# A change to a kernel

A Trainium2 kernel in Tile for eight cores. Each change is traced through the code before it is run; then its result is given, and at the end why.

## The inputs

From the reference program:

~~~python
D_MODEL = 1024
BATCH = 1
SEQ = 1024
DEPTH = 1
D_A = 2 * D_MODEL
CHUNK = 128
G_A = D_A // 128
N_HEADS_B = 8
HEAD_DIM_B = 128
D_B = N_HEADS_B * HEAD_DIM_B
PATTERNS = ((128, 1), (512, 4), (2048, 16))
N_SIDE = 64
BLK = 64
NEG = -1e30
EPS = 1e-6
SPLIT_WIDTHS = (D_A, D_A, D_A, D_B, D_B, D_B, D_B, D_MODEL, D_MODEL)
N_IN = sum(SPLIT_WIDTHS)
SPLIT_OFFS = tuple(int(o) for o in np.cumsum(SPLIT_WIDTHS)[:-1])
kernel_name = "hybrid_gmlp_dilated_attn_encoder"
_first_inputs = setup_float32
_narrow_inputs = setup_float32
_drawn_inputs = setup_float32
def setup_float32(seed: int = 0) -> dict:
    key = jax.random.key(0)
    ks = jax.random.split(key, 14)
    f32 = jnp.float32
    nrm = lambda k, shape, scale: jax.random.normal(k, shape, f32) * scale
    return {
        "x": jax.random.normal(ks[0], (BATCH, SEQ, D_MODEL), f32),
        "w_in": nrm(ks[1], (DEPTH, D_MODEL, N_IN), D_MODEL ** -0.5),
        "b_gate": nrm(ks[2], (DEPTH, 2 * D_MODEL), 0.02),
        "g_pre": 1.0 + nrm(ks[3], (DEPTH, D_MODEL), 0.02),
        "g_post": 1.0 + nrm(ks[4], (DEPTH, D_MODEL), 0.02),
        "sgu_ln_g": 1.0 + nrm(ks[5], (DEPTH, D_A), 0.02),
        "sgu_ln_b": nrm(ks[6], (DEPTH, D_A), 0.02),
        "w_spatial": nrm(ks[7], (DEPTH, G_A, CHUNK, CHUNK), CHUNK ** -0.5),
        "b_spatial": 1.0 + nrm(ks[8], (DEPTH, G_A, CHUNK), 0.1),
        "w_proj_a": nrm(ks[9], (DEPTH, D_A, D_MODEL), D_A ** -0.5),
        "w_proj_b": nrm(ks[10], (DEPTH, D_B, D_MODEL), D_B ** -0.5),
        "w_out": nrm(ks[11], (DEPTH, D_MODEL, D_MODEL), D_MODEL ** -0.5),
    }
def setup_float32(seed=0):
    import zlib
    import numpy as np
    out = dict(_first_inputs(seed))
    spreads = {}
    factors = {}
    for name, (base, spread) in spreads.items():
        noise = np.random.default_rng([zlib.crc32(name.encode()), seed]).standard_normal(out[name].shape)
        drawn = base * np.exp(spread * noise) if base else spread * noise
        out[name] = __import__('jax').numpy.asarray(drawn.astype(out[name].dtype))
    for name, factor in factors.items():
        out[name] = (out[name] * factor).astype(out[name].dtype)
    return out
def setup_float32(seed=0):
    out = dict(_narrow_inputs(seed))
    wider = {'b_gate': 11.25, 'g_post': 4.57, 'sgu_ln_g': 6.56, 'sgu_ln_b': 6.38}
    for name, times in wider.items():
        mean = out[name].mean()
        out[name] = (mean + times * (out[name] - mean)).astype(out[name].dtype)
    return out
def setup_float32(seed=0):
    import zlib
    import numpy as np
    out = dict(_drawn_inputs(seed))
    spreads = {}
    factors = {}
    for name, (base, spread) in spreads.items():
        noise = np.random.default_rng([zlib.crc32(name.encode()), seed]).standard_normal(out[name].shape)
        drawn = base * np.exp(spread * noise) if base else spread * noise
        out[name] = __import__('jax').numpy.asarray(drawn.astype(out[name].dtype))
    for name, factor in factors.items():
        out[name] = (out[name] * factor).astype(out[name].dtype)
    return out
def setup_inputs():
    return {k: jnp.asarray(v).astype(jnp.bfloat16) for k, v in setup_float32(0).items()}
~~~

## The kernel

This version passes the check below.

~~~python
import math
import numpy as np
import concourse.bass as bass
from concourse import mybir
from concourse.kernels.custom_comms.operand import DstId, remote_transfer
from concourse.libnrt import (
    PhysicalAddress,
    get_dma_mask_from_physical,
    logical_to_physical_core_id,
)
from concourse.kernels.custom_comms.mesh import (
    tile_mesh_allgather_device,
    tile_mesh_alltoall_device,
)
BF = mybir.dt.bfloat16
F32 = mybir.dt.float32
AF = mybir.ActivationFunctionType
OP = mybir.AluOpType
GROUPS = [list(range(8))]
D, S, NH = 1024, 1024, 8
DA = 2048
EPS = 1e-6
NTB = 480
TW = 3 * 256 + NTB
ET = mybir.EngineType
def input_shard_spec():
    a8 = ("core_a", "core_b", "hbm")
    return {
        "sgu_ln_g": (None, a8),
        "sgu_ln_b": (None, a8),
        "w_spatial": (None, a8, None, None),
        "b_spatial": (None, a8, None),
    }
def bias_tables():
    row = np.arange(128)
    tq = (4 * (row % 32) + row // 32)[:, None]
    w = np.arange(256)[None, :]
    d = np.abs(w - 64 - tq)
    n = np.abs(np.arange(NTB)[None, :] - 224 - (row % 32)[:, None])
    cnt = (n <= 64).astype(np.float64) + (n % 4 == 0)
    out = np.empty((NH, 128, TW), np.float32)
    for h in range(NH):
        slope = 2.0 ** (-8.0 * (h + 1) / NH)
        for v, ok in enumerate((w >= 64, w >= 0, w < 192)):
            out[h, :, 256 * v:256 * (v + 1)] = np.where((d <= 64) & ok, -slope * d, -1e30)
        out[h, :, 768:] = np.where(cnt > 0, -slope * 4 * n + np.log(np.maximum(cnt, 1)), -1e30)
    return out
def rank0_route(arm):
    rank = arm.logical % 8
    dst = logical_to_physical_core_id(arm.logical - rank, arm.node_id_4, trn_type="TRN2")
    pa = PhysicalAddress.from_phys(dst)
    return rank, pa.rid, pa.pnc, get_dma_mask_from_physical(arm.pa.phys, dst)
def kernel(tc, ins, outs):
    nc = tc.nc
    V, A, P, T, SP = nc.vector, nc.scalar, nc.gpsimd, nc.tensor, nc.sync
    x = ins["x"][0]
    w_in = ins["w_in"][0]
    out = outs[0][0]
    tabs = nc.inline_tensor(bias_tables(), name="attn_bias")
    ident = nc.inline_tensor(np.eye(128, dtype=np.float32), name="ident")
    pid = nc.partition_id()
    with (
        tc.sbuf_pool(name="c", bufs=1) as c,
        tc.sbuf_pool(name="w2", bufs=2) as w2,
        tc.sbuf_pool(name="w3", bufs=3) as w3,
        tc.psum_pool(name="mm", bufs=6) as pm,
        tc.psum_pool(name="ps", bufs=2) as pss,
        tc.manual_schedule(engines={ET.PE, ET.Activation, ET.DVE}),
    ):
        A.preload_act_table_set("natural_log_exp_and_others")
        idf = c.tile([128, 128], F32, name="idf")
        A.dma_start(idf[:], ident[:, :])
        xall = c.tile([128, 8, 1024], BF, name="xall", tag="xall")
        xs = [xall[:, b, :] for b in range(8)]
        wi = w_in.rearrange("(p k) n -> p k n", p=128)
        def wload(name, off, width, **kw):
            t = c.tile([128, 4, 2, width], BF, name=name, **kw)
            SP.dma_start(t[:].rearrange("p j e n -> p (j e) n"), wi[:, :, bass.ds(pid * width + off, width)])
            return t
        def xload(b):
            SP.dma_start(xs[b], x[128 * b:128 * (b + 1), :])
        xload(0)
        g_pre = c.tile([128, 1024], BF, name="g_pre", tag="gpost")
        SP.dma_start(g_pre[:], ins["g_pre"][0:1, :].broadcast_to([128, 1024]))
        xload(1)
        w_va = wload("w_va", DA, 256)
        for b in range(2, 8):
            xload(b)
        w_u = wload("w_u", 0, 256)
        w_qk = c.tile([128, 2, 4, 2, 128], BF, name="w_qk")
        w_vz = c.tile([128, 2, 4, 2, 128], BF, name="w_vz")
        w_q, w_k, w_vb, w_zb = w_qk[:, 0], w_qk[:, 1], w_vz[:, 0], w_vz[:, 1]
        def hload(t, o):
            SP.dma_start(t.rearrange("p j e n -> p (j e) n"), wi[:, :, bass.ds(pid * 128 + 3 * DA + 1024 * o, 128)])
        hload(w_k, 1)
        hload(w_q, 0)
        hload(w_vb, 2)
        bias = c.tile([128, TW], F32, name="bias")
        SP.dma_start(bias[:], tabs[bass.ds(pid, 1), :, :].rearrange("o p x -> (o p) x"))
        w_z = wload("w_z", 2 * DA, 256)
        hload(w_zb, 3)
        ws = c.tile([128, 2, 128], BF, name="ws")
        SP.dma_start(ws[:], ins["w_spatial"][0].rearrange("g p q -> p g q"))
        bs = c.tile([1, 2, 128], BF, name="bs")
        SP.dma_start(bs[:], ins["b_spatial"][0:1, :, :])
        lng = c.tile([128, 256], BF, name="lng")
        SP.dma_start(lng[:], ins["sgu_ln_g"][0:1, :].broadcast_to([128, 256]))
        lnb = c.tile([128, 256], BF, name="lnb")
        SP.dma_start(lnb[:], ins["sgu_ln_b"][0:1, :].broadcast_to([128, 256]))
        bg = c.tile([128, 16], BF, name="bg")
        SP.dma_start(bg[:], ins["b_gate"][0].rearrange("(m p) -> p m", p=128), allow_slow_non_contiguous=True)
        w_gs, wpa, wpbs, wos = [], [], [], []
        def late(lst, name, tag, shape, src):
            t = c.tile(shape, BF, name=name, tag=tag)
            A.dma_start(t[:], src)
            lst.append(t)
        def ld_g(i):
            o = 3 * DA + 4 * 1024 + 512 * i
            late(w_gs, f"w_g{i}", f"w_g{i}", [128, 8, 512], wi[:, :, o:o + 512])
        def ld_pa(i):
            late(wpa, f"wpa{i}", f"wpa{i}", [128, 4, 1024], ins["w_proj_a"][0].rearrange("(k p) n -> p k n", p=128)[:, 4 * i:4 * i + 4, :])
        def ld_pb(i):
            late(wpbs, f"wpb{i}", ["w_va", "w_u", "w_qk", "w_z"][i], [128, 2, 1024],
                 ins["w_proj_b"][0].rearrange("(k p) n -> p k n", p=128)[:, 2 * i:2 * i + 2, :])
        def ld_o(i):
            late(wos, f"wo{i}", f"w_g{i}", [128, 4, 1024], ins["w_out"][0].rearrange("(k p) n -> p k n", p=128)[:, 4 * i:4 * i + 4, :])
        xown = c.tile([128, 1024], BF, name="xown")
        SP.dma_start(xown[:], x[bass.ds(pid * 128, 128), :])
        zero = c.tile([128, 512], BF, name="zero")
        V.memset(zero[:], 0.0)
        epsc = c.tile([128, 1], F32, name="epsc")
        V.memset(epsc[:], EPS)
        lhalf = c.tile([128, 1], F32, name="lhalf")
        V.memset(lhalf[:], math.log(0.5))
        ones = c.tile([1, 128], BF, name="ones")
        V.memset(ones[:], 1.0)
        bgh = c.tile([128, 16], F32, name="bgh")
        P.tensor_scalar(bgh[:], bg[:], 0.5, None, OP.mult)
        idb = c.tile([128, 128], BF, name="idb")
        P.tensor_copy(idb[:], idf[:])
        pw = pm.tile([128, 512], F32, name="mm")
        for i in range(11):
            T.matmul(pw[:], zero[:, 0:128], zero[:], start=True, stop=True)
        xT = c.tile([128, 4, 1024, 2], BF, name="xT")
        xTf = xT[:].rearrange("p j t e -> p j (t e)").bitcast(F32)
        vg = c.tile([128, 8, 256], BF, name="vg")
        vb = c.tile([128, 8, 128], BF, name="vb")
        st = c.tile([128, 8, 2], F32, name="st")
        junk = c.tile([128, 1024], BF, name="junk", tag="ya")
        ss = c.tile([128, 8], F32, name="ss")
        rr = c.tile([128, 8], F32, name="rr")
        def rms(b):
            A.activation(junk[:], xs[b], AF.Square, accum_out=ss[:, b:b + 1])
            A.activation(rr[:, b:b + 1], ss[:, b:b + 1], AF.Ln, bias=epsc[:], scale=1.0 / D)
            A.activation(rr[:, b:b + 1], rr[:, b:b + 1], AF.Exp, scale=-0.5)
        xn, pt = {}, {}
        def gmul(b, eng):
            xn[b] = w3.tile([128, 1024], BF, name="xnp" if eng is P else "xnv")
            eng.tensor_tensor(xn[b][:], xs[b], g_pre[:], OP.mult)
        def xnorm(b):
            V.tensor_scalar(xn[b][:], xn[b][:], rr[:, b:b + 1], None, OP.mult)
        def trans(b):
            pt[b] = pss.tile([128, 4, 128], F32, name="big")
            for j in range(4):
                T.transpose(pt[b][:, j, :], xn[b][:].bitcast(F32).rearrange("t (p j) -> t j p", j=4)[:, j, :], idf[:])
        def evac(b, eng):
            o = xTf[:, :, 128 * b:128 * (b + 1)]
            if eng is V:
                V.tensor_copy(o, pt[b][:])
            else:
                A.copy(o, pt[b][:])
        pvs = {}
        def v_a(b):
            if b % 2 == 0:
                pvs[b // 2] = pm.tile([128, 2, 256], F32, name="mm")
            pv = pvs[b // 2][:, b % 2, :]
            for j in range(4):
                for e in range(2):
                    T.matmul(pv, xT[:, j, 128 * b:128 * (b + 1), e], w_va[:, j, e, :],
                             start=(b % 2 == 0 and j + e == 0), stop=(j + e == 4), skip_group_check=True)
        def v_out(i):
            A.activation(vg[:, 2 * i:2 * i + 2, :], pvs[i][:], AF.Gelu_apprx_tanh)
        def v_stat(b):
            s6 = w2.tile([128, 6], F32, name="s6")
            V.bn_stats(s6[:], vg[:, b, :])
            V.bn_aggr(st[:, b, :], s6[:])
        for b in range(8):
            rms(b)
        for b in (3, 5, 7):
            gmul(b, P)
        gmul(0, V)
        xnorm(0)
        trans(0)
        gmul(1, V)
        evac(0, V)
        xnorm(1)
        v_a(0)
        trans(1)
        gmul(2, V)
        evac(1, V)
        v_a(1)
        xnorm(2)
        for b in range(2, 8):
            trans(b)
            if b < 7:
                xnorm(b + 1)
            evac(b, V)
            if b in (2, 4):
                gmul(b + 2, V)
            if b >= 3:
                v_a(b - 1)
        v_a(7)
        for i in range(4):
            v_out(i)
            v_stat(2 * i)
            v_stat(2 * i + 1)
        m2 = c.tile([128, 8], F32, name="m2")
        V.tensor_tensor(m2[:], st[:, :, 0], st[:, :, 0], OP.mult)
        V.tensor_tensor(st[:, :, 1], st[:, :, 1], m2[:], OP.add)
        sta = c.tile([128, 8, 16], F32, name="sta")
        tile_mesh_allgather_device(
            tc, sta[:], st[:].rearrange("p b s -> p (b s)"), "R p f -> S p R f", replica_groups=GROUPS
        )
        xTo = c.tile([128, 4, 128, 2], BF, name="xTo")
        V.tensor_copy(
            xTo[:].rearrange("p j t e -> p j (t e)"),
            xT[:].rearrange("p j t e -> p j (t e)")[:, :, bass.ds(pid * 256, 256)],
        )
        def proj(w, m, h):
            p = pm.tile([128, 512], F32, name="mm")
            for j in range(4):
                for e in range(2):
                    T.matmul(
                        p[:], w[:, j, e, 128 * m:128 * (m + 1)], xT[:, j, 512 * h:512 * (h + 1), e],
                        start=(j + e == 0), stop=(j == 3 and e == 1),
                    )
            return p
        uz = c.tile([128, 2, 1024], BF, name="uz")
        zb = c.tile([128, 1024], BF, name="zb")
        for m in range(2):
            for h in range(2):
                p = proj(w_u, m, h)
                A.activation(uz[:, m, 512 * h:512 * (h + 1)], p[:], AF.Gelu_apprx_tanh)
                ld_g(2 * m + h)
        sum2 = c.tile([128, 16], F32, name="sum2")
        V.tensor_reduce(sum2[:], sta[:].rearrange("p r f -> p f r"), axis=mybir.AxisListType.X, op=OP.add)
        V.tensor_scalar(sum2[:], sum2[:], 0.125, None, OP.mult)
        mv = sum2[:].rearrange("p (b s) -> p b s", s=2)
        var = c.tile([128, 8], F32, name="var")
        V.tensor_tensor(var[:], mv[:, :, 0], mv[:, :, 0], OP.mult)
        V.tensor_tensor(var[:], mv[:, :, 1], var[:], OP.subtract)
        V.tensor_scalar(var[:], var[:], 0.0, EPS, OP.max, OP.add)
        A.preload_act_table_set("natural_log_exp_and_others")
        rstd = c.tile([128, 8], F32, name="rstd")
        A.activation(rstd[:], var[:], AF.Ln)
        A.activation(rstd[:], rstd[:], AF.Exp, scale=-0.5)
        for b in range(8):
            V.tensor_scalar(vg[:, b, :], vg[:, b, :], mv[:, b, 0:1], rstd[:, b:b + 1], OP.subtract, OP.mult)
        V.tensor_tensor(vg[:], vg[:], lng[:].unsqueeze(1).broadcast_to([128, 8, 256]), OP.mult)
        V.tensor_tensor(vg[:], vg[:], lnb[:].unsqueeze(1).broadcast_to([128, 8, 256]), OP.add)
        wsT = c.tile([128, 2, 128], BF, name="wsT")
        for g in range(2):
            p = pm.tile([128, 128], BF, name="mm")
            T.transpose(p[:], ws[:, g, :], idb[:])
            V.tensor_copy(wsT[:, g, :], p[:])
        qT = c.tile([128, 8, 4, 32], BF, name="qT")
        kT = c.tile([128, 1152], BF, name="kT")
        kc = c.tile([128, 4, 256], BF, name="kc")
        V.memset(kT[:, 0:64], 0.0)
        V.memset(kT[:, 1088:1152], 0.0)
        for h in range(2):
            p = proj(w_k, 0, h)
            A.copy(kT[:, 64 + 512 * h:64 + 512 * (h + 1)], p[:])
            V.tensor_copy(kc[:, :, 128 * h:128 * (h + 1)], p[:].rearrange("e (n r) -> e r n", r=4))
            ld_pa(h)
        for h in range(2):
            p = proj(w_q, 0, h)
            A.mul(qT[:, 4 * h:4 * h + 4, :, :], p[:].rearrange("e (b n r) -> e b r n", b=4, r=4), 128 ** -0.5)
            ld_pa(2 + h)
        A.preload_act_table_set("exp_and_others")
        PT = c.tile([128, 8, 4, 128], BF, name="PT", tag="xall")
        vbc = c.tile([128, 2, 4, 128], BF, name="vbc")
        vd = nc.dram_tensor("vd", [1024, 128], BF)
        mns, prs, ls, pss_ = {}, {}, {}, {}
        def scores(b):
            ps = pss_[b] = pss.tile([128, 512], F32, name="big")
            T.matmul(ps[:, 0:256], qT[:, b, :, :].rearrange("e r n -> e (r n)"), kT[:, 128 * b:128 * b + 256],
                     start=True, stop=True, skip_group_check=True)
            for r in range(4):
                T.matmul(ps[32 * r:32 * (r + 1), 256:512], qT[:, b, r, :], kc[:, r, :],
                         start=True, stop=True, skip_group_check=True, tile_position=(0, 32 * r))
        def smax(b):
            ps = pss_[b]
            sb = w2.tile([128, 512], F32, name="sb")
            mx = w2.tile([128, 2], F32, name="mx")
            v = 256 * (0 if b == 0 else 2 if b == 7 else 1)
            o = 768 + 224 - 32 * b
            V.tensor_tensor_reduce(sb[:, 0:256], ps[:, 0:256], bias[:, v:v + 256], -1.0, 3e38, OP.add, OP.min, mx[:, 0:1])
            V.tensor_tensor_reduce(sb[:, 256:512], ps[:, 256:512], bias[:, o:o + 256], -1.0, mx[:, 0:1], OP.add, OP.min, mx[:, 1:2])
            pr = prs[b] = w2.tile([128, 512], BF, name="pr")
            ls[b] = w2.tile([128, 1], F32, name="l")
            A.activation(pr[:], sb[:], AF.Exp, bias=mx[:, 1:2], scale=-1.0, accum_out=ls[b][:])
        dgs = {}
        def snorm(b):
            rl = w2.tile([128, 1], F32, name="rl")
            V.reciprocal(rl[:], ls[b][:])
            dgs[b] = w2.tile([128, 128], BF, name="dg")
            V.tensor_scalar(dgs[b][:], idb[:], rl[:], None, OP.mult)
        def ptrans(b):
            pt = pm.tile([128, 4, 128], F32, name="mm")
            for i in range(4):
                T.matmul(pt[:, i, :], prs[b][:, 128 * i:128 * (i + 1)], dgs[b][:], start=True, stop=True, skip_group_check=True)
            A.copy(PT[:, b, :, :], pt[:])
        def vb_half(h):
            p = pm.tile([128, 4, 128], F32, name="mm")
            for q in range(4):
                i = 4 * h + q
                for j in range(4):
                    for e in range(2):
                        kw = dict(start=(q + j + e == 0), stop=(j == 3 and e == 1), skip_group_check=True)
                        if i < 7:
                            T.matmul(p[:, q, :], xT[:, j, 64 + 128 * i:192 + 128 * i, e], w_vb[:, j, e, :], **kw)
                        else:
                            T.matmul(p[0:64, q, :], xT[:, j, 960:1024, e], w_vb[:, j, e, :], tile_position=(0, 0), **kw)
                            T.matmul(p[64:128, q, :], xT[:, j, 0:64, e], w_vb[:, j, e, :], tile_position=(0, 64), **kw)
            V.tensor_copy(vb[:, 4 * h:4 * h + 4, :], p[:])
        def z_step(m, h):
            hs = slice(512 * h, 512 * (h + 1))
            p = proj(w_z, m, h)
            th = w2.tile([128, 512], BF, name="th")
            A.activation(th[:], p[:], AF.Tanh, scale=0.5)
            def rest():
                zs = w2.tile([128, 512], BF, name="zs")
                V.scalar_tensor_tensor(zs[:], th[:], 1.0, p[:], OP.add, OP.mult)
                V.tensor_tensor(uz[:, m, hs], uz[:, m, hs], zs[:], OP.mult)
            return rest
        def zb_step(h):
            p = proj(w_zb, 0, h)
            th = w2.tile([128, 512], BF, name="th")
            A.activation(th[:], p[:], AF.Tanh, scale=0.5)
            return lambda: V.scalar_tensor_tensor(zb[:, 512 * h:512 * (h + 1)], th[:], 1.0, p[:], OP.add, OP.mult)
        gate = c.tile([128, 16, 128], BF, name="gate")
        def g_step(m4):
            p = pm.tile([128, 4, 128], F32, name="mm")
            for mm in range(4):
                for j in range(4):
                    for e in range(2):
                        T.matmul(p[:, mm, :], w_gs[m4][:, 2 * j + e, 128 * mm:128 * (mm + 1)], xTo[:, j, :, e],
                                 start=(j + e == 0), stop=(j == 3 and e == 1))
            for mm in range(4):
                m = 4 * m4 + mm
                A.activation(gate[:, m, :], p[:, mm, :], AF.Tanh, bias=bgh[:, m:m + 1], scale=0.5)
        ya = c.tile([128, 8, 2, 128], BF, name="ya")
        yaT = c.tile([128, 8, 2, 128], BF, name="yaT")
        def sgu():
            for g in range(2):
                for h in range(2):
                    p = pm.tile([128, 512], F32, name="mm")
                    T.matmul(p[:].rearrange("p (r t) -> p r t", r=4), ones[:], bs[:, g, :].unsqueeze(1).broadcast_to([1, 4, 128]), start=True, stop=False, skip_group_check=True)
                    for q in range(4):
                        b = 4 * h + q
                        T.matmul(p[:, 128 * q:128 * (q + 1)], vg[:, b, 128 * g:128 * (g + 1)], wsT[:, g, :],
                                 start=False, stop=(q == 3), skip_group_check=True)
                    V.scalar_tensor_tensor(
                        ya[:, 4 * h:4 * h + 4, g, :], p[:].rearrange("p (b t) -> p b t", b=4), 0.5,
                        uz[:, g, 512 * h:512 * (h + 1)].rearrange("p (b t) -> p b t", b=4), OP.mult, OP.mult,
                    )
            tile_mesh_alltoall_device(
                tc, yaT[:].rearrange("p r i t -> p r (i t)"), ya[:].rearrange("p r i t -> p r (i t)"), replica_groups=GROUPS
            )
        fill = [lambda: z_step(0, 0), lambda: z_step(0, 1), lambda: z_step(1, 0), lambda: z_step(1, 1),
                lambda: zb_step(0), lambda: zb_step(1), lambda: g_step(0), lambda: g_step(1)]
        vb_half(0)
        scores(0)
        scores(1)
        smax(0)
        vb_half(1)
        SP.dma_start(vd[64:960, :].rearrange("(i p) e -> p i e", p=128), vb[:, 0:7, :])
        SP.dma_start(vd[960:1024, :], vb[0:64, 7, :])
        SP.dma_start(vd[0:64, :], vb[64:128, 7, :])
        for i in range(2):
            SP.dma_start(vbc[:, i, :, :], vd[512 * i:512 * (i + 1), :].rearrange("(p r) e -> p r e", r=4))
        rest = None
        for b in range(8):
            snorm(b)
            if b < 7:
                smax(b + 1)
            if rest:
                rest()
            rest = fill[b]()
            ptrans(b)
            if b < 6:
                scores(b + 2)
            if b < 3:
                ld_pb(b)
            if b == 5:
                sgu()
        ld_pb(3)
        gpost = c.tile([128, 1024], BF, name="gpost")
        A.dma_start(gpost[:], ins["g_post"][0:1, :].broadcast_to([128, 1024]))
        g_step(2)
        yb = c.tile([128, 1024], BF, name="yb")
        for h in range(2):
            p = pm.tile([128, 4, 4, 32], F32, name="mm")
            for q in range(4):
                b = 4 * h + q
                for i in range(2):
                    T.matmul(p[:, q, :, :].rearrange("e r n -> e (r n)"), vb[:, (b - 1 + i) % 8, :], PT[:, b, i, :],
                             start=(q + i == 0), stop=False, skip_group_check=True)
            for r in range(4):
                for i in range(2):
                    T.matmul(p[:, :, r, :], vbc[:, i, r, :], PT[:, 4 * h:4 * h + 4, 2 + i, 32 * r:32 * (r + 1)],
                             start=False, stop=(r + i == 4), skip_group_check=True)
            for q in range(4):
                b = 4 * h + q
                tok = lambda t: t[:, 128 * b:128 * (b + 1)].rearrange("e (n r) -> e r n", r=4)
                V.scalar_tensor_tensor(tok(yb), p[:, q, :, :], 0.5, tok(zb), OP.mult, OP.mult)
        ybT = c.tile([128, 8, 128], BF, name="ybT")
        tile_mesh_alltoall_device(
            tc, ybT[:], yb[:].rearrange("p (r t) -> p r t", r=8), replica_groups=GROUPS
        )
        g_step(3)
        ld_o(0)
        ld_o(1)
        A.preload_act_table_set("natural_log_exp_and_others")
        mT = c.tile([128, 8, 128], BF, name="mT")
        ta = c.tile([128, 8, 128], F32, name="ta", tag="f4")
        for h in range(2):
            q = slice(4 * h, 4 * h + 4)
            psA = pm.tile([128, 4, 128], F32, name="mm")
            for m in range(4):
                o = 128 * (4 * h + m)
                for k in range(16):
                    T.matmul(psA[:, m, :], wpa[k // 4][:, k % 4, o:o + 128], yaT[:, k // 2, k % 2, :], start=(k == 0), stop=(k == 15))
            V.scalar_tensor_tensor(ta[:, q, :], gate[:, q, :], 1.0, psA[:], OP.add, OP.mult)
        for h in range(2):
            q = slice(4 * h, 4 * h + 4)
            psB = pm.tile([128, 4, 128], F32, name="mm")
            for m in range(4):
                o = 128 * (4 * h + m)
                for k in range(8):
                    T.matmul(psB[:, m, :], wpbs[k // 2][:, k % 2, o:o + 128], ybT[:, k, :], start=(k == 0), stop=(k == 7))
            tb = w2.tile([128, 4, 128], F32, name="tb", tag="sb")
            V.scalar_tensor_tensor(tb[:], gate[:, 8 + 4 * h:12 + 4 * h, :], 1.0, psB[:], OP.add, OP.mult)
            V.tensor_tensor(mT[:, q, :], ta[:, q, :], tb[:], OP.add)
        po = [pss.tile([128, 512], F32, name="big") for h in range(2)]
        junk3 = c.tile([128, 1024], BF, name="junk3", tag="ya")
        s2 = c.tile([128, 2], F32, name="s2")
        yg = c.tile([128, 1024], F32, name="yg", tag="f4")
        for kk in range(2):
            for h in range(2):
                for k in range(4 * kk, 4 * kk + 4):
                    T.matmul(po[h][:], mT[:, k, :], wos[k // 4][:, k % 4, 512 * h:512 * (h + 1)], start=(k == 0), stop=(k == 7))
        for h in range(2):
            hs = slice(512 * h, 512 * (h + 1))
            A.activation(junk3[:, hs], po[h][:], AF.Square, accum_out=s2[:, h:h + 1])
            V.tensor_tensor(yg[:, hs], po[h][:], gpost[:, hs], OP.mult)
        sq = c.tile([128, 1], F32, name="sq")
        V.tensor_tensor(sq[:], s2[:, 0:1], s2[:, 1:2], OP.add)
        A.activation(sq[:], sq[:], AF.Ln, bias=epsc[:], scale=0.25 / D)
        A.activation(sq[:], sq[:], AF.Exp, bias=lhalf[:], scale=-0.5)
        fin = c.tile([128, 1024], BF, name="fin")
        allo = c.tile([128, 8, 1024], BF, name="allo", tag="xall")
        for h in range(2):
            hs = slice(512 * h, 512 * (h + 1))
            V.scalar_tensor_tensor(fin[:, hs], yg[:, hs], sq[:], xown[:, hs], OP.mult, OP.add)
        with tc.collective(replica_groups=GROUPS, shared_outs=[allo[:]], sems=2) as cc:
            for arm in tc.SwitchCoreId([ET.Pool], n=256):
                rank, rid, pnc, mask = rank0_route(arm)
                if rank == 0:
                    cc.wait_entry_barrier(synchronizes=[allo[:]])
                    total = sum(
                        bin(get_dma_mask_from_physical(
                            logical_to_physical_core_id(arm.logical + r, arm.node_id_4, trn_type="TRN2"), arm.pa.phys
                        )).count("1")
                        for r in range(1, 8)
                    )
                    for h in range(2):
                        cc.wait_inc(cc.sems[h], total, acquire=[allo[:, 1:, 512 * h:512 * (h + 1)]])
                else:
                    for h in range(2):
                        hs = slice(512 * h, 512 * (h + 1))
                        cc.remote_dma_fused([
                            remote_transfer(
                                dst_ids=[DstId(rid=rid, pnc=pnc)], dma_engine_mask=mask, remote_sem=cc.sems[h].sem,
                                src=fin[:, hs], dst=allo[:, rank, hs],
                            )
                        ])
        SP.dma_start(out[0:128, :], fin[:])
        with tc.If(pid == 0):
            for h in range(2):
                hs = slice(512 * h, 512 * (h + 1))
                SP.dma_start(out.rearrange("(r p) f -> p r f", p=128)[:, 1:, hs], allo[:, 1:, hs])
~~~

## The check

Each version is built for the chip and then run in the instruction-level simulator with its race detector on. The run must end, and the outputs must be finite and agree with the reference within bounds. A version can fail by a data race, a semaphore race, a deadlock, NaN or inf, wrong values, a read of memory that it has not written, or a refusal by the build. The simulator fills memory that was never written with NaN and refuses most reads of bytes that still belong to an earlier tile. Tile gives a tile its slot at its first write; tiles of one tag take their slots in the order in which the code first writes them, while other ready work may be reordered; a deadlock over slots is found when the kernel is built.

## Change 1, to the kernel above

~~~diff
--- before.py
+++ after.py
@@ -57,6 +57,7 @@
     w_in = ins["w_in"][0]
     out = outs[0][0]
     tabs = nc.inline_tensor(bias_tables(), name="attn_bias")
+    pairs = nc.inline_tensor(np.tile(np.eye(64, dtype=np.float32), (2, 2)), name="pairs")
     ident = nc.inline_tensor(np.eye(128, dtype=np.float32), name="ident")
     pid = nc.partition_id()
     with (
@@ -65,7 +66,7 @@
         tc.sbuf_pool(name="w3", bufs=3) as w3,
         tc.psum_pool(name="mm", bufs=6) as pm,
         tc.psum_pool(name="ps", bufs=2) as pss,
-        tc.manual_schedule(engines={ET.PE, ET.Activation, ET.DVE}),
+        tc.manual_schedule(engines={ET.PE, ET.Activation, ET.DVE, ET.SP}),
     ):
         A.preload_act_table_set("natural_log_exp_and_others")
         idf = c.tile([128, 128], F32, name="idf")
@@ -80,7 +81,7 @@
         def xload(b):
             SP.dma_start(xs[b], x[128 * b:128 * (b + 1), :])
         xload(0)
-        g_pre = c.tile([128, 1024], BF, name="g_pre", tag="gpost")
+        g_pre = c.tile([128, 1024], BF, name="g_pre")
         SP.dma_start(g_pre[:], ins["g_pre"][0:1, :].broadcast_to([128, 1024]))
         xload(1)
         w_va = wload("w_va", DA, 256)
@@ -124,8 +125,12 @@
                  ins["w_proj_b"][0].rearrange("(k p) n -> p k n", p=128)[:, 2 * i:2 * i + 2, :])
         def ld_o(i):
             late(wos, f"wo{i}", f"w_g{i}", [128, 4, 1024], ins["w_out"][0].rearrange("(k p) n -> p k n", p=128)[:, 4 * i:4 * i + 4, :])
-        xown = c.tile([128, 1024], BF, name="xown")
-        SP.dma_start(xown[:], x[bass.ds(pid * 128, 128), :])
+        xown = c.tile([128, 2, 512], BF, name="xown")
+        xo = x[bass.ds(pid * 128, 128), :].rearrange("(c p) f -> p c f", c=2)
+        for h in range(2):
+            SP.dma_start(xown[64 * h:64 * (h + 1), :, :], xo[:, :, 512 * h:512 * (h + 1)])
+        pm2 = c.tile([128, 128], F32, name="pm2")
+        SP.dma_start(pm2[:], pairs[:, :])
         zero = c.tile([128, 512], BF, name="zero")
         V.memset(zero[:], 0.0)
         epsc = c.tile([128, 1], F32, name="epsc")
@@ -396,8 +401,11 @@
             if b == 5:
                 sgu()
         ld_pb(3)
-        gpost = c.tile([128, 1024], BF, name="gpost")
-        A.dma_start(gpost[:], ins["g_post"][0:1, :].broadcast_to([128, 1024]))
+        gpost = c.tile([128, 512], BF, name="gpost2")
+        for h in range(2):
+            A.dma_start(gpost[64 * h:64 * (h + 1), :], ins["g_post"][0:1, 512 * h:512 * (h + 1)].broadcast_to([64, 512]))
+        ld_o(0)
+        ld_o(1)
         g_step(2)
         yb = c.tile([128, 1024], BF, name="yb")
         for h in range(2):
@@ -419,51 +427,60 @@
         tile_mesh_alltoall_device(
             tc, ybT[:], yb[:].rearrange("p (r t) -> p r t", r=8), replica_groups=GROUPS
         )
+        mT = c.tile([128, 8, 128], BF, name="mT")
+        ta = c.tile([128, 2, 8, 64], F32, name="ta", tag="f4")
+        fin = c.tile([128, 2, 512], BF, name="fin")
+        yg = c.tile([128, 2, 512], F32, name="yg")
+        junk3 = c.tile([128, 512], BF, name="junk3", tag="ya")
+        s2 = c.tile([128, 2], F32, name="s2")
+        sq = c.tile([128, 2], F32, name="sq")
+        po = {}
+        def pa(ch):
+            ts = slice(64 * ch, 64 * (ch + 1))
+            psA = pm.tile([128, 8, 64], F32, name="mm")
+            for m in range(8):
+                for k in range(16):
+                    T.matmul(psA[:, m, :], wpa[k // 4][:, k % 4, 128 * m:128 * (m + 1)], yaT[:, k // 2, k % 2, ts],
+                             start=(k == 0), stop=(k == 15))
+            V.scalar_tensor_tensor(ta[:, ch, :, :], gate[:, 0:8, ts], 1.0, psA[:], OP.add, OP.mult)
+        def pb(ch):
+            ts = slice(64 * ch, 64 * (ch + 1))
+            for h in range(2):
+                psB = pm.tile([128, 4, 64], F32, name="mm")
+                q = slice(4 * h, 4 * h + 4)
+                for m in range(4):
+                    o = 128 * (4 * h + m)
+                    for k in range(8):
+                        T.matmul(psB[:, m, :], wpbs[k // 2][:, k % 2, o:o + 128], ybT[:, k, ts], start=(k == 0), stop=(k == 7))
+                tb = w2.tile([128, 4, 64], F32, name="tb")
+                V.scalar_tensor_tensor(tb[:], gate[:, 8 + 4 * h:12 + 4 * h, ts], 1.0, psB[:], OP.add, OP.mult)
+                V.tensor_tensor(mT[:, q, ts], ta[:, ch, q, :], tb[:], OP.add)
+        def wo(ch):
+            po[ch] = pss.tile([128, 512], F32, name="big")
+            for k in range(8):
+                for h in range(2):
+                    T.matmul(po[ch][64 * h:64 * (h + 1), :], mT[:, k, 64 * ch:64 * (ch + 1)],
+                             wos[k // 4][:, k % 4, 512 * h:512 * (h + 1)], start=(k == 0), stop=(k == 7),
+                             tile_position=(0, 64 * h), skip_group_check=True)
+            A.activation(junk3[:], po[ch][:], AF.Square, accum_out=s2[:, ch:ch + 1])
+            V.tensor_tensor(yg[:, ch, :], po[ch][:], gpost[:], OP.mult)
+        def norm(ch):
+            pq = pm.tile([128, 1], F32, name="mm")
+            T.matmul(pq[:], pm2[:], s2[:, ch:ch + 1], start=True, stop=True)
+            A.activation(sq[:, ch:ch + 1], pq[:], AF.Ln, bias=epsc[:], scale=0.25 / D)
+            A.activation(sq[:, ch:ch + 1], sq[:, ch:ch + 1], AF.Exp, bias=lhalf[:], scale=-0.5)
+            V.scalar_tensor_tensor(fin[:, ch, :], yg[:, ch, :], sq[:, ch:ch + 1], xown[:, ch, :], OP.mult, OP.add)
+        pa(0)
+        pb(0)
         g_step(3)
-        ld_o(0)
-        ld_o(1)
         A.preload_act_table_set("natural_log_exp_and_others")
-        mT = c.tile([128, 8, 128], BF, name="mT")
-        ta = c.tile([128, 8, 128], F32, name="ta", tag="f4")
-        for h in range(2):
-            q = slice(4 * h, 4 * h + 4)
-            psA = pm.tile([128, 4, 128], F32, name="mm")
-            for m in range(4):
-                o = 128 * (4 * h + m)
-                for k in range(16):
-                    T.matmul(psA[:, m, :], wpa[k // 4][:, k % 4, o:o + 128], yaT[:, k // 2, k % 2, :], start=(k == 0), stop=(k == 15))
-            V.scalar_tensor_tensor(ta[:, q, :], gate[:, q, :], 1.0, psA[:], OP.add, OP.mult)
-        for h in range(2):
-            q = slice(4 * h, 4 * h + 4)
-            psB = pm.tile([128, 4, 128], F32, name="mm")
-            for m in range(4):
-                o = 128 * (4 * h + m)
-                for k in range(8):
-                    T.matmul(psB[:, m, :], wpbs[k // 2][:, k % 2, o:o + 128], ybT[:, k, :], start=(k == 0), stop=(k == 7))
-            tb = w2.tile([128, 4, 128], F32, name="tb", tag="sb")
-            V.scalar_tensor_tensor(tb[:], gate[:, 8 + 4 * h:12 + 4 * h, :], 1.0, psB[:], OP.add, OP.mult)
-            V.tensor_tensor(mT[:, q, :], ta[:, q, :], tb[:], OP.add)
-        po = [pss.tile([128, 512], F32, name="big") for h in range(2)]
-        junk3 = c.tile([128, 1024], BF, name="junk3", tag="ya")
-        s2 = c.tile([128, 2], F32, name="s2")
-        yg = c.tile([128, 1024], F32, name="yg", tag="f4")
-        for kk in range(2):
-            for h in range(2):
-                for k in range(4 * kk, 4 * kk + 4):
-                    T.matmul(po[h][:], mT[:, k, :], wos[k // 4][:, k % 4, 512 * h:512 * (h + 1)], start=(k == 0), stop=(k == 7))
-        for h in range(2):
-            hs = slice(512 * h, 512 * (h + 1))
-            A.activation(junk3[:, hs], po[h][:], AF.Square, accum_out=s2[:, h:h + 1])
-            V.tensor_tensor(yg[:, hs], po[h][:], gpost[:, hs], OP.mult)
-        sq = c.tile([128, 1], F32, name="sq")
-        V.tensor_tensor(sq[:], s2[:, 0:1], s2[:, 1:2], OP.add)
-        A.activation(sq[:], sq[:], AF.Ln, bias=epsc[:], scale=0.25 / D)
-        A.activation(sq[:], sq[:], AF.Exp, bias=lhalf[:], scale=-0.5)
-        fin = c.tile([128, 1024], BF, name="fin")
-        allo = c.tile([128, 8, 1024], BF, name="allo", tag="xall")
-        for h in range(2):
-            hs = slice(512 * h, 512 * (h + 1))
-            V.scalar_tensor_tensor(fin[:, hs], yg[:, hs], sq[:], xown[:, hs], OP.mult, OP.add)
+        wo(0)
+        pa(1)
+        norm(0)
+        pb(1)
+        wo(1)
+        norm(1)
+        allo = c.tile([128, 2, 8, 512], BF, name="allo", tag="xall")
         with tc.collective(replica_groups=GROUPS, shared_outs=[allo[:]], sems=2) as cc:
             for arm in tc.SwitchCoreId([ET.Pool], n=256):
                 rank, rid, pnc, mask = rank0_route(arm)
@@ -475,19 +492,21 @@
                         )).count("1")
                         for r in range(1, 8)
                     )
-                    for h in range(2):
-                        cc.wait_inc(cc.sems[h], total, acquire=[allo[:, 1:, 512 * h:512 * (h + 1)]])
+                    for ch in range(2):
+                        cc.wait_inc(cc.sems[ch], total, acquire=[allo[:, ch, 1:, :]])
                 else:
-                    for h in range(2):
-                        hs = slice(512 * h, 512 * (h + 1))
+                    for ch in range(2):
                         cc.remote_dma_fused([
                             remote_transfer(
-                                dst_ids=[DstId(rid=rid, pnc=pnc)], dma_engine_mask=mask, remote_sem=cc.sems[h].sem,
-                                src=fin[:, hs], dst=allo[:, rank, hs],
+                                dst_ids=[DstId(rid=rid, pnc=pnc)], dma_engine_mask=mask, remote_sem=cc.sems[ch].sem,
+                                src=fin[:, ch, :], dst=allo[:, ch, rank, :],
                             )
                         ])
-        SP.dma_start(out[0:128, :], fin[:])
+        oview = out.rearrange("(r c p) f -> c p r f", c=2, p=64)
+        for ch in range(2):
+            for h in range(2):
+                SP.dma_start(oview[ch, :, 0, 512 * h:512 * (h + 1)], fin[64 * h:64 * (h + 1), ch, :])
         with tc.If(pid == 0):
-            for h in range(2):
-                hs = slice(512 * h, 512 * (h + 1))
-                SP.dma_start(out.rearrange("(r p) f -> p r f", p=128)[:, 1:, hs], allo[:, 1:, hs])
+            for ch in range(2):
+                for h in range(2):
+                    SP.dma_start(oview[ch, :, 1:, 512 * h:512 * (h + 1)], allo[64 * h:64 * (h + 1), ch, 1:, :])
~~~

### Trace

1. The diff in order.
 - `pairs`: a DRAM constant, 128x128 fp32, with 1.0 where row and column agree mod 64.
 - `manual_schedule` gains `ET.SP`, so SP's DMAs keep the written order.
 - `g_pre` gets its own tag; `gpost` becomes [128,512], named `gpost2`.
 - `xown` becomes [128,2,512], filled by two DMAs; `pm2` is new.
 - `ld_o(0)` and `ld_o(1)` move ahead of `g_step(2)`, on tags `w_g0` and `w_g1`.
 - The tail becomes `pa`, `pb`, `wo`, `norm` per 64-token chunk `ch`. `ta`, `yg`, `tb` and `fin` are reshaped, `yg` leaves tag `f4`, and `tb` leaves `sb`.
 - `g_step(3)` now stands after `pa(0)` and `pb(0)`.
 - `allo` becomes [128,2,8,512]. The collective's two semaphores count by chunk, and the output goes through `oview`.

2. Layout of `xown`. With `xo` as `(c p) f -> p c f`, c=2, partition p of half h holds tokens p and 64+p, columns 512h to 512h+511. `fin[64h+p, ch]` therefore means token 64ch+p, columns 512h onward. `wo(ch)` writes `po[ch][64*h:64*(h+1), :]` from `mT[:, k, 64ch:64ch+64]` and the `512*h` columns of `wos`, which matches. `gpost[64h:64h+64]` holds `g_post` columns from 512h, which also matches. `oview` with `(r c p) f -> c p r f` puts token 128r+64c+p at [c,p,r], agreeing with `fin` and `allo`. The layouts are consistent.

3. PSUM. `psA` is 8*64*4 = 2048 bytes, one bank; `psB` is 1024; `pq` is tiny. Per m, `pa` runs a whole group (k=0 start to k=15) before the next m starts, so a start clearing the bank's bits harms no open group. `wo` interleaves h=0 and h=1 with starts at k=0 on partitions 0-63 and 64-127. The Trainium skill's PSUM page states that a start clears bits only over the quadrants written, and quadrants 0-1 and 2-3 are disjoint. `tile_position=(0, 64*h)` agrees with the output's start partition. `pm2` and `s2[:, ch:ch+1]` are both fp32 in SBUF. `pq` on partition 64h+p sums `s2` over both halves of token p, so the mean square is complete.

4. Does the moved `ld_o` find its slots free? `wo0` takes `w_g0`, last read by `g_step(0)` (fill at b=6); `wo1` takes `w_g1`, last read by `g_step(1)` (b=7). Both precede it, and the ACT queue's wait is on PE matmuls already issued. `g_step(2)` and `g_step(3)` read `w_g2` and `w_g3`, which are untouched. No cycle arises here.

5. SP in written order: loads, the `vd` stores after `vb_half(1)`, the `vbc` loads, then outputs. `bias` and the weights come before anything waiting on PE; the last SP items wait on `fin` and `allo`. The `vd` stores wait on a V copy whose inputs were loaded earlier on SP. Whether the collective helpers place work on SP is not shown.

6. Space, bytes per partition, small tiles rounded to 32.
 - Loads in `c`: idf 512, xall 16384, g_pre 2048, w_va, w_u, w_qk, w_vz, w_z 20480, bias 4992, ws, bs, lng, lnb 2048, bg 32, w_g 32768, wpa 32768, xown 2048, pm2 512: 114592.
 - Then zero 1024, idb 256, xT 16384, vg 4096, vb 2048, ya 4096, xTo 2048, uz 4096, zb 2048, sta 512, wsT 512, qT 2048, kT 2304, kc 2048, vbc 2048, gate 4096, yaT 4096: 53760, making 168352.
 - Then gpost2 1024, yb 2048, ybT 2048, mT 2048, ta 4096, fin 2048, yg 4096: 17408, making 185760; ones and small tiles 736 give 186496.
 - `w2`: 6528 twice is 13056. `w3`: two names of 2048, three slots, 12288.
 - The total is 211840 against about 208 KiB, so about 1,000 remain. The printed tiles fit narrowly; any SBUF held by the helpers is not shown.

7. `gate`: who writes what before `pb(0)` reads it? `g_step(m4)` has `m = 4 * m4 + mm` and writes `gate[:, m, :]`. `g_step(0)` writes 0-3, `g_step(1)` 4-7 (both in `fill`, b=6 and 7), `g_step(2)` 8-11 after `ld_pb(3)`, `g_step(3)` 12-15. `pa(0)` reads `gate[:, 0:8, 0:64]`, which is written.

8. `pb(0)` by hand:
 - h=0 reads `gate[:, 8 + 4 * h:12 + 4 * h, ts]`, indices 8-11, written by `g_step(2)`.
 - h=1 reads 12-15, tokens 0-63.

 The only writer of 12-15 is `g_step(3)`, whose call stands on the line after `pb(0)`. Could the schedule save it? The dependency follows trace order: the read comes first, so the later Tanh write is ordered behind it (a write after a read), and no edge makes V wait for `g_step(3)`. ACT and DVE are also under `manual_schedule`. Does any earlier tile leave data there? `gate` has its own tag in a one-buffer pool, and nothing else writes those indices.

9. Consequence. V's `scalar_tensor_tensor` into `tb` for ch=0, h=1 reads `gate` bytes that no instruction has written, on every core. They hold the NaN fill, so `tb`, then `mT[:, 4:8, 0:64]`, would carry it into `po[0]`. In the removed code `g_step(3)` preceded both psA and psB loops; that ordering is what was lost. `pb(1)` comes after `g_step(3)` and is sound.

10. Remaining: the collective. Each sender's `ch` transfer raises `cc.sems[ch]`, and rank 0 waits `total` per semaphore, as the halves did before. `allo[:, ch, rank, :]` and the acquire on `allo[:, ch, 1:, :]` match. `allo` on tag `xall` follows `PT`, whose last reads precede the tail. `junk3` on tag `ya` is 1024 bytes and follows the alltoall's read of `ya`.

11. Weighing. The read of `gate[:, 12:16, 0:64]` before its only writer happens on every schedule and every core, well ahead of the output. The narrow space sum is a lesser possibility that the printed tiles do not exceed. The forecast is a failure by reading memory that was never written, with NaN as its symptom if the read itself is let through.

Verdict before the run: it reads memory that it has not written, or goes out of bounds (chance of passing: 3 in 100).

### Result

The version read memory that it had not written, or went out of bounds.

~~~text
concourse.bass_interp.WorkerFailure: Worker process crashed during simulation: 1 (exit code 1), 2 (exit code 1), 3 (exit code 1), 4 (exit code 1), 5 (exit code 1), 6 (exit code 1), 7 (exit code 1), 8 (exit code 1)
Worker 1 raised RuntimeError: Attempt to read data for sbuf tensor gate_533 (id: 73) accessed memory that's uninitialized
(The other workers' errors are in this exception's `raised`, and on stderr.)
~~~

## Trying a fix

Step 8 of the trace found this fault. The uninitialized tensor gate_533 in Worker 1's message is `gate`, and the bytes are `gate[:, 12:16, 0:64]`, read by `pb(0)` with h=1. A repair must place `g_step(3)` ahead of `pb(0)`; `pa(0)` may stay first.

~~~diff
--- before.py
+++ after.py
@@ -472,6 +472,6 @@
             V.scalar_tensor_tensor(fin[:, ch, :], yg[:, ch, :], sq[:, ch:ch + 1], xown[:, ch, :], OP.mult, OP.add)
         pa(0)
+        g_step(3)
         pb(0)
-        g_step(3)
         A.preload_act_table_set("natural_log_exp_and_others")
         wo(0)
~~~

With `g_step(3)` traced first, its Tanh writes of indices 12-15 precede both reads in `pb(0)`. `g_step(3)` reads `w_g3` and `xTo`, both already filled, and its PSUM slot needs only earlier readers. No tile is added, so the space total is unchanged, and the build already passed. What remains is a later fault hidden by the crash: the interleaved starts in `wo`, or the collective by chunk. Both agree with the code, so a pass is likely. Chance of passing: 90 in 100.

The patched version passed the check.

The pass confirms that `gate[:, 12:16, 0:64]` now has its writer above `pb(0)`; the interleaved starts in `wo` and the collective by chunk also pass the simulator, though the patched version was not run on a chip. The patch cures the fault. It gives up `g_step(3)` as PE work placed between `pb(0)` and `wo(0)`. Placing `g_step(3)` above `pa(0)` would also put the writer first.

## Why change 1 failed

The deciding rule is Tile's: dependencies follow the order in which accesses are traced, so a read written first gets no wait on a later writer. Before the change, `g_step(3)` stood above both the psA and the psB loop, and every index of `gate` had its writer above its readers.

A chip would be harmed too (not run): the code makes VectorE multiply by one plus whatever SBUF holds there, and the product goes through `mT[:, 4:8, 0:64]` into `po[0]` and the output.

The trace in hindsight. Steps 7 and 8 decided it and hold. Step 6's total recounts to 211840 bytes, about 1,000 below the limit of about 208 KiB. Its doubt about SBUF held by the helpers is settled for the build, since the patched version declares the same tiles and fits. Step 5 left open whether the helpers place work on SP; those lines are not printed, and the passing run shows no stall. Steps 3, 4 and 10, on the starts in `wo`, the moved `ld_o` calls and the collective, concern lines that the patched version keeps, so the simulator accepts them; the chip is not settled by that. The trace named no second fault.

To carry over. When a tail is split into chunks and calls are reordered, list which call writes each index range of a shared tile and check that the write whose value a read needs stands above that read; a read traced first gets no wait on that write.
